# A change to a kernel

A Trainium2 kernel in raw Bass. Each change is traced through the code before it is run; then its result is given, and at the end why.

## The inputs

From the reference program:

~~~python
D_MODEL = 1024
BATCH = 1
SEQ = 256
DEPTH = 2
N_A_LAYERS = DEPTH // 2
N_B_LAYERS = DEPTH - N_A_LAYERS
HEAD_DIM = 64
RWKV_HEADS = D_MODEL // HEAD_DIM
DECAY_LORA = 64
AAA_LORA = 64
GATE_LORA = 160
ATTN_HEADS = D_MODEL // HEAD_DIM
KV_HEADS = 4
GROUP = ATTN_HEADS // KV_HEADS
WINDOW = 128
BLOCK = 128
D_FF = 2816
CONV_WIDTH = 3
RMS_EPS = 1e-6
GN_EPS = 64e-5
NEG_INF = -1e30
N_MIXERS = 2
CHUNK = 128
GMLP_WIDTH = 2 * D_MODEL
GMLP_GROUPS = 8
GMLP_GROUP_DIM = GMLP_WIDTH // GMLP_GROUPS
FOX_HEAD_DIM = 64
FOX_HEADS = D_MODEL // FOX_HEAD_DIM
FOX_WIDTH = FOX_HEADS * FOX_HEAD_DIM
Q_BLOCK = 128
D_FF_2 = 4 * D_MODEL
N_GMLP = (DEPTH + 1) // 2
N_FOX = DEPTH // 2
LN_EPS = 1e-5
_drawn_inputs = setup_inputs
def setup_inputs(seed=0):
    out = dict(first_inputs(seed))
    for name, value in second_inputs(seed + 1).items():
        if name != "x":
            out[name + "_2"] = value
    return out
def setup_inputs(seed=0):
    import zlib
    import numpy as np
    out = dict(_drawn_inputs(seed))
    spreads = {}
    factors = {'w_decay1': 8.0,
     'w_decay2': 8.0,
     'sinks': 5.565,
     'conv_b': 3.408,
     'gmlp_ln_g_2': 8.0,
     'gmlp_ln_b_2': 8.0,
     'fox_q_g_2': 30.947,
     'fox_k_g_2': 33.54,
     'mix_norm_g_2': 5.824,
     'mlp_norm_g_2': 3.805}
    for name, (base, spread) in spreads.items():
        noise = np.random.default_rng([zlib.crc32(name.encode()), seed]).standard_normal(out[name].shape)
        drawn = base * np.exp(spread * noise) if base else spread * noise
        out[name] = __import__('jax').numpy.asarray(drawn.astype(out[name].dtype))
    for name, factor in factors.items():
        out[name] = (out[name] * factor).astype(out[name].dtype)
    return out
~~~

## The kernel

This version passes the check below. Parts that the changes do not touch are left out, as marked.

~~~python
from contextlib import ExitStack
import concourse.bass as bass
from concourse import mybir
ACT = mybir.ActivationFunctionType
ALU = mybir.AluOpType
F32 = mybir.dt.float32
F32R = mybir.dt.float32r
AXX = mybir.AxisListType.X
P = 128
T = 256
NT = T // P
D = 1024
# ... lines 13 to 21 left out
RAW, RING = 6, 3
# ... lines 23 to 97 left out
def build(nc, A, out):
# ... lines 99 to 105 left out
    with ExitStack() as ctx:
# ... lines 107 to 113 left out
        uhi = sb("uhi", [P, RING, 1024], F32R)
# ... lines 115 to 122 left out
        ident = sb("ident", [P, P])
# ... lines 124 to 133 left out
        def S(off, n=2048):
            return sc_[:, off:off + n]
        def bank(b, n=512, off=0):
            return ps[:, 512 * b + off:512 * b + off + n]
# ... lines 138 to 237 left out
        hi_done = sem("hi_done")
        lo_done = sem("lo_done")
        unit_done = sem("unit_done")
# ... lines 241 to 374 left out
        def ring_of(m):
            if m not in O_AHEAD:
                return uhi[:, m % RING, :], ulo[:, m % RING, :]
            e = O_AHEAD.index(m)
            return [b[:, 4 * e:4 * e + 4, :].rearrange("p f t -> p (f t)") for b in (xm_hi, xm_lo)]
        def ring_unit(buf, m, n):
            r = ring_of(m)[0 if buf is uhi else 1]
            return r if kind(n) == "D" else r.rearrange("p (k c) -> p k c", c=128)
        def split_hi(act, m, i=None):
# ... lines 384 to 393 left out
            nc.scalar.activation(ring_unit(uhi, m, n), raw_unit(n, j), ACT.Copy).then_inc(hi_done, 1)
        def split_lo(dve, m, i=None):
# ... lines 396 to 400 left out
            nc.vector.tensor_tensor(ring_unit(ulo, m, n), raw_unit(n, j),
                                    ring_unit(uhi, m, n).bitcast(F32), ALU.subtract).then_inc(lo_done, 1)
# ... lines 403 to 409 left out
        def mm(o, l, r, start, stop):
            return nc.tensor.matmul(o, l, r, start=start, stop=stop, skip_group_check=True)
        def u_unit(pe, m, o, mhi, mlo, i=None):
            u = 0 if i is None else 12 * i
            pe.wait_ge(lo_done, u + m + 1)
            for k in range(NF):
                wh, wl = (b[:, m % RING, 128 * k:128 * k + 128] for b in (uhi, ulo))
# ... lines 417 to 420 left out
        def u_units_first(pe, m, outs, mhi, mlo, n0, hi_split, lo_split):
            w = [[b[:, (m + j) % RING, :].rearrange("p (k c) -> p k c", c=128) for b in (uhi, ulo)] for j in range(len(outs))]
# ... lines 423 to 435 left out
        def d_unit(pe, m, lhi, llo, first, final, i=None, base=0, n0=None):
            u = 0 if i is None else 12 * i
            pe.wait_ge(lo_done, u + m + 1)
            wh, wl = uhi[:, m % RING, :], ulo[:, m % RING, :]
# ... lines 440 to 460 left out
        def d_last_pair(pe, m, lhi, llo, base=0):
            def products(tok, j, half, final):
                t, c = slice(P * tok, P * tok + P), slice(512 * half, 512 * half + 512)
                wh, wl = uhi[:, (m + j) % RING, c], ulo[:, (m + j) % RING, c]
# ... lines 465 to 491 left out
        def _(sp):
# ... lines 493 to 587 left out
        def _(pool):
# ... lines 589 to 608 left out
            nc.gpsimd.memset(ident[:, :], 0.0)
# ... lines 610 to 614 left out
            keep(ident[:, :], [[-1, P]], 0, 1, ALU.not_equal, 1.0)
# ... lines 616 to 638 left out
            step(nc.gpsimd.memset(causal[:, :], 1.0))
            nc.gpsimd.memset(bones[0:64, 0:64], 1.0)
            step(nc.gpsimd.memset(bones[64:128, 64:128], 1.0))
            keep(causal[:, :], [[1, P]], 0, -1)
            for k in (0, 1):
                keep(blocks[:, k, :], [[1, P]], -1, -1)
            keep(blocks[:, 1, :].rearrange("p (b r) -> p b r", r=16), [[-16, 8], [0, 16]], 0, 1)
            keep(blocks[:, 2, :].rearrange("p (b r) -> p b r", r=16), [[16, 8], [0, 16]], -1, -1)
            for h in range(2):
                r = slice(64 * h, 64 * h + 64)
                nc.gpsimd.tensor_copy(tm[r, 0, :], causal[r, r])
                nc.gpsimd.tensor_copy(tm[r, 1:4, :], blocks[r, 0:3, r])
                last = nc.gpsimd.tensor_copy(tm[r, 4, :], ident[r, r])
            step(last)
            pool.sem_inc(built, 1)
            pool.wait_ge(tr_done, 4)
            head_selectors()
            pool.sem_inc(heads_built, 1)
            def row(dst, src, s):
                n = src.shape[-1]
                pool.dma_start(dst, src.to_broadcast([P, n])).then_inc(s, 16)
            g = A["norm_g"]
            row(gb[:, 2, :], A["gn_b"][0:1, :], gb_in[2])
            pool.wait_ge(gnb_done, 2)
            row(gb[:, 2, :], A["gn_g"][0:1, :], gb_in[2])
            pool.wait_ge(tr_done, 4 * 2)
            row(gb[:, 0, :], g[0, 1:2, :], gb_in[0])
            pool.wait_ge(x_ready, 1)
            row(gb[:, 1, :], g[0, 3:4, :], gb_in[1])
            row(gb[:, 0, :], g[1, 1:2, :], gb_in[0])
            row(gb[:, 2, :], g[1, 3:4, :], gb_in[2])
            pool.wait_ge(tr_done, 4 * 3)
            kz = S(W_KZ).rearrange("p (g u t) -> p g u t", u=2, t=T)
            step(nc.gpsimd.memset(kz[0:64, :, 1, :], 0.0))
            step(nc.gpsimd.memset(kz[64:128, :, 0, :], 0.0))
            pool.sem_inc(kz_built, 1)
            step(nc.gpsimd.memset(S(AT_MASK, 384), 0.0))
            for o in (0, 256):
                keep(S(AT_MASK + o, P), [[-1, P]], 0, 1, fill=-1e30)
            keep(S(AT_MASK + 128, P), [[1, P]], -1, -1, fill=-1e30)
            pool.dma_start(S(AT_SINK, H), A["sinks"][0:1, :].to_broadcast([P, H])).then_inc(aux_in, 16)
            pool.sem_inc(mask_done, 1)
            pool.wait_ge(x_ready, 3)
            pool.dma_start(S(G_W, 1024).rearrange("p (g s) -> p g s", s=P),
                           A["gmlp_w_s_2"][0].rearrange("g t s -> t g s")).then_inc(aux_in, 16)
            pool.dma_start(S(G_BS, 1024), A["gmlp_b_s_2"].rearrange("a g t -> a (g t)").to_broadcast([P, 1024]))\
                .then_inc(aux_in, 16)
            pool.dma_start(S(G_LG, 2048), A["gmlp_ln_g_2"][0:1, :].to_broadcast([P, 2048])).then_inc(aux_in, 16)
            pool.dma_start(S(G_LB, 2048), A["gmlp_ln_b_2"][0:1, :].to_broadcast([P, 2048])).then_inc(aux_in, 16)
            pool.wait_ge(tr_done, 4 * 7)
            pool.dma_start(S(F_WF, 128).rearrange("p (k h) -> p k h", h=H),
                           A["fox_w_in_2"][0].rearrange("(k p) c -> p k c", p=P)[:, :, 4096:4112])\
                .then_inc(aux_in, 16)
            bf = A["fox_b_f_2"].rearrange("a (j u) -> u j a", u=2)
            for u in range(2):
                pool.dma_start(S(F_BF, 1)[8 * u:8 * u + 8, :], bf[u], allow_slow_non_contiguous=True)\
                    .then_inc(aux_in, 16)
            pool.wait_ge(aux_in, 16 * 8)
            nc.gpsimd.tensor_copy(S(F_WP, 128).rearrange("p (k u j) -> p k u j", u=2, j=8),
                                  S(F_WF, 128).rearrange("p (k j u) -> p k u j", u=2, j=8)).then_inc(wf_done, 1)
            pool.wait_ge(wf_done, 1)
            qz, kz = fox_z(F_QZ), fox_z(F_KZ)
            for z, fill in ((kz, 0.0), (qz, 1.0)):
                if fill:
                    pool.wait_ge(tr_done, 4 * 8)
                step(nc.gpsimd.memset(z[0:64, :, 1, :], fill))
                step(nc.gpsimd.memset(z[64:128, :, 0, :], fill))
            pool.sem_inc(kz_built, 1)
            step(nc.gpsimd.memset(S(AT_MASK, 384), 0.0))
            for o in (0, 256):
                keep(S(AT_MASK + o, P), [[-1, P]], 0, 1, fill=-3e38)
            pool.sem_inc(mask_done, 1)
            pool.wait_ge(cum_done, 1)
            for u in range(2):
                pool.dma_start(kz[64 * (1 - u):64 * (1 - u) + 1, :, u, :],
                               S(F_CUM, T)[8 * u:8 * u + 8, :]).then_inc(cum_in, 16)
        @block.tensor
        def _(pe):
            def gated_transposes(tok, b):
                for f in range(4):
# ... lines 719 to 725 stand in the diff
                            pe.wait_ge(xs_done, 5 * n + XS_PIECES.index((tok, b)) + 1)
                        for f in range(2):
                            c = (2 * b + f) * P
                            last = nc.tensor.transpose(bank(b, P, T * f + P * tok), xs[:, tok, c:c + P], ident[:, :])
                        if tok == 1:
                            last.then_inc(tr_done, 1)
            def proj(name, q0, mhi, mlo, pairs=4, n0=None, hi_split=xhi_done, lo_split=xlo_done, between=None,
                     last=None):
                m0 = unit0(at[name])
                for q in range(pairs):
                    if q == 3 and last is not None:
                        last()
                    if q == 1 and between is not None:
                        between()
                    if q0 + q >= 4:
                        pe.wait_ge(proj_done, q0 + q - 3)
                    outs = [bank(4 + (q0 + q) % 4, T, T * j) for j in range(2)]
                    if n0 == 0 and q == 0:
                        u_units_first(pe, m0, outs[0:1], mhi, mlo, n0, hi_split, lo_split)
                        u_unit(pe, m0 + 1, outs[1], mhi, mlo)
                        continue
                    if n0 is not None and q == 0:
                        u_units_first(pe, m0, outs, mhi, mlo, n0, hi_split, lo_split)
                        continue
                    for j in range(2):
                        u_unit(pe, m0 + 2 * q + j, outs[j], mhi, mlo)
            def vectors(groups, b):
                for k, g in enumerate(groups):
                    rows = VEC_ROWS[g]
                    last = nc.tensor.transpose(bank(b, rows, P * k), stg[0:rows, g, :], ident[0:rows, 0:rows])
                last.then_inc(vec_ps, 1)
            def head_sums(sq, b):
                for e in range(2):
                    for i in range(4):
                        last = mm(bank(b, T)[32 * i:32 * i + 32, :], head_cols[:, 2 * i + e, :], sq[:, 2 * i + e, :],
                                  e == 0, e == 1)
                last.then_inc(fsum_ps, 1)
            def spread(row, b0, done):
                for t in range(2):
                    for i in range(4):
                        r = slice(32 * i, 32 * i + 32)
                        last = mm(bank(b0 + i, T, T * t), head_rows[r, 2 * i + t, :], row[r, :], True, True)
                        if t == 1:
                            last.then_inc(done, 1)
            pe.wait_ge(built, 1)
            pe.wait_ge(gains_in, 32)
            vectors([0], 4)
            norm(0)
            l1a, l2, l1g = (raw[:, n % RAW, :] for n in special[0:3])
            pe.wait_ge(landed[special[0] % RAW], landed_at(special[0]))
            for k in range(NF):
                if k == 0:
                    pe.wait_ge(hT_done, 2)
                pe.wait_ge(hT_done, k + 1)
                mm(bank(7, T), l1a[:, 128 * k:128 * k + 128], hT[:, k, 1:T + 1], k == 0, False)
            for k in range(NF):
                if k == 0:
                    pe.wait_ge(lw_done, 1)
                if k % 2 == 0:
                    pe.wait_ge(xx_done, k // 2 + 1)
                last = mm(bank(7, T), l1a[:, 1024 + 128 * k:1152 + 128 * k], f3(S(S_X))[:, k, :], False, k == NF - 1)
            last.then_inc(lora_ps, 2)
            pe.wait_ge(consts_in, 16 * NCONST)
            vectors([1, 2, 3, 4], 2)
            def before_last_r():
                pe.wait_ge(lora_done, 2)
            proj("r", 0, xn_hi, xn_lo, n0=0, hi_split=rhi_done, lo_split=rlo_done, last=before_last_r)
            pe.wait_ge(landed[special[1] % RAW], landed_at(special[1]))
            for q in range(4):
                pe.wait_ge(proj_done, q + 1)
                if q == 2:
                    pe.wait_ge(vec_done, 2)
                for t in range(2):
                    f = 2 * q + t
                    for j, done in enumerate((lora2_ps, lora2a_ps)):
                        hj = slice(64 * j, 64 * j + 64)
                        last = mm(bank(4 * (1 - j) + q, T, T * t), l2[hj, P * f:P * f + P], lh[hj, :], True, True)
                        if t == 1:
                            last.then_inc(done, 1)
            pe.wait_ge(landed[special[2] % RAW], landed_at(special[2]))
# ... lines 806 to 840 left out
            def core(name, i, g):
# ... lines 842 to 894 left out
                elif name == "tok":
                    for q in range(2):
                        for j in range(4):
                            last = nc.tensor.transpose(o[q][:, P * j:P * j + P],
                                                       (bt, kt_)[g][:, 4 * q + j, P * i:P * i + P], ident[:, :])
# ... lines 900 to 1039 left out
            for e in range(4):
                pe.wait_ge(lo_done, m + e + 1)
                wh, wl = (b[:, (m + e) % RING, :].rearrange("p (k c) -> p k c", c=512) for b in (uhi, ulo))
# ... lines 1043 to 1055 left out
            def swa_keys():
# ... lines 1057 to 1059 left out
                for b in range(2):
                    for g in range(2):
                        for tok in range(NT):
                            last = nc.tensor.transpose(bank(b, P, T * g + P * tok), kdup[:, tok, 2 * b + g, :],
                                                       ident[:, :])
# ... lines 1065 to 1067 left out
            def attention(a, name, q, k, v):
                N0 = 16 * a
                def half_transposes(s, tok):
                    pe.wait_ge(att_on, 4 * a + 2 * s + 2)
                    for b in range(2):
                        for f in range(2):
                            c = (4 * s + 2 * b + f) * P
                            last = nc.tensor.transpose(bank(2 * s + b, P, T * f + P * tok), xs[:, tok, c:c + P],
                                                       ident[:, :])
                        if tok == 1:
                            last.then_inc(att_ot, 1)
                for h in range(H + 3):
# ... lines 1080 to 1086 left out
                    if 2 <= h < H + 2:
# ... lines 1088 to 1092 left out
                        for c in (0, 128, 256):
                            last = nc.tensor.transpose(o[:, c:c + 128], att_P(h - 2)[:, c:c + 128], ident[:, :])
# ... lines 1095 to 1131 left out
            for g in range(NPG):
                last = nc.tensor.transpose(bank(6 + g // 4, P, P * (g % 4)), S(G_W, 1024)[:, P * g:P * g + P],
                                           ident[:, :])
# ... lines 1135 to 1223 left out
            def head_transposes(which, b0):
                pe.wait_ge(fn_done, 2 * which + 2)
                for b in range(4):
                    for f in range(2):
                        for tok in range(NT):
                            c = (2 * b + f) * P
                            last = nc.tensor.transpose(bank(b0 + b, P, T * f + P * tok), xs[:, tok, c:c + P],
                                                       ident[:, :])
# ... lines 1232 to 1256 left out
        def _(act):
# ... lines 1258 to 1699 left out
        def _(dve):
# ... lines 1701 to 2336 left out
~~~

## The check

Each version is built for the chip and then run in the instruction-level simulator with its race detector on. The run must end, and the outputs must be finite and agree with the reference within bounds. A version can fail by a data race, a semaphore race, a deadlock, NaN or inf, wrong values, a read of memory that it has not written, or a refusal by the build. The simulator fills memory that was never written with NaN and refuses most reads of bytes that still belong to an earlier tile.

## Change 1, to the kernel above

~~~diff
--- before.py
+++ after.py
@@ -719,7 +719,10 @@
                     c = (4 * b + f) * P
                     last = nc.tensor.transpose(bank(b, P, P * f), YG[:, tok, c:c + P], ident[:, :])
                 last.then_inc(tr_done, 1)
+            WARM_BANK = (None, 3, 7, 3, 7, 3, 7, 3, 7)
             def norm(n):
+                for _ in range((0, 14, 14, 14, 14, 6, 6, 6, 6)[n] if n < 8 else 0):
+                    mm(bank(WARM_BANK[n]), uhi[:, 0, 0:128], uhi[:, 0, 0:512], True, True)
                 for tok in range(NT):
                     for b in range(4):
                         if (tok, b) in XS_PIECES:
~~~

### Trace

1. The diff has one hunk, with two parts.
   - It adds `WARM_BANK = (None, 3, 7, 3, 7, 3, 7, 3, 7)`, a Python tuple.
   - At the head of `norm(n)`, before the `tok`/`b` loops, it adds 0 matmuls for n = 0, 14 for n = 1..4, 6 for n = 5..7, and 0 for n = 8. Each writes `bank(3)` or `bank(7)` in full and reads `uhi[:, 0, 0:128]` and `uhi[:, 0, 0:512]`. No wait or increment is added.

2. Trips by hand. At n = 0 the range is empty, so `bank(None)` is never formed. At n = 1 there are 14 matmuls into bank 3, at n = 2 there are 14 into bank 7, at n = 5 there are 6 into bank 3, and at n = 7 there are 6 into bank 3. At n = 8 the conditional gives 0. Tuple index 7 exists, so no index error arises.

3. Legality. `uhi` is `[P, RING, 1024]` in F32R. The stationary slice is [128, 128] and the moving slice [128, 512]. The output is 512 fp32 elements, 2048 bytes, from column 512*3 or 512*7: exactly one bank. The Trainium skill's PSUM page allows one matmul output of up to one bank. Both operands have one dtype and start at partition 0. This closes.

4. Are the operand bytes written before the first read? Unit m = 0 sits in slot 0 % 3 = 0 unless it is in `O_AHEAD`. `proj("r", 0, ..., n0=0)` comes after `norm(0)` and consumes ring units through `u_units_first` and `u_unit`, the latter with `pe.wait_ge(lo_done, u + m + 1)`. The lo split reads `ring_unit(uhi, m, n)`, so its completion implies that uhi was filled. By n = 1, slot 0 holds finite data. Junk products stay in PSUM, so no NaN follows from this.

5. Do the junk values damage results? `start=True` overwrites and leaves bits set in that bank. The norm transposes into banks 0..3 are fp32 and come later on the same queue. For bank 7, `proj` groups in banks 4..7 begin anew. The Trainium skill says a `first_mm` matmul clears the bank's bits, so junk does not persist under groups started that way. The printed `mm` passes `start` through, and `vectors`, `proj` and `spread` begin fresh.

6. Is bank 3 or 7 still being read by ScalarE or VectorE when the warm matmul starts? The norm's own transposes wait on `xs_done`, but the new matmuls stand before that wait. Alternating 3 and 7 fits a pattern of output projections in one half of PSUM and down projections in the other. The last bank readers would then have fed splits that PE already awaited. The lines that fix the last readers are left out, so this place stays open.

7. Is slot 0 of `uhi` stable while PE reads it? Its writer is ScalarE: `nc.scalar.activation(ring_unit(uhi, m, n), raw_unit(n, j), ACT.Copy).then_inc(hi_done, 1)`. That writes slot `m % RING`, with RING = 3. The wait before it is left out, but `unit_done` exists for releasing units, and it is signalled by the matmuls that consumed the slot.

8. Follow it around `norm(1)`. Suppose the mixer's last ring units are m-1, m, m+1, one of which has slot 0. When PE finishes that unit, the release counts up. The warm matmuls come after it on PE's queue and raise nothing. ScalarE may then split the next unit of the same slot while 14 matmuls of 512 columns still read it. The release signal was given before those reads, so it cannot cover them.

9. Could another edge order the refill after the reads? Matmuls and transposes complete in program order, so a ScalarE wait on this norm's `tr_done` would cover them. That works only if every refill of slot 0 stands after such a wait in ScalarE's program. A three-deep weight ring exists to split weights ahead. `u_units_first` takes separate `hi_split` and `lo_split` arguments for the activations, and it expects weight units ready when the first activation piece arrives. Any three consecutive ring units include slot 0. Units split during the norm hit it at one of the seven norms, since slot 0 is fixed while m moves. ScalarE's order is left out, so this remains likely rather than shown.

10. Deadlock and semaphore counts. No semaphore is touched, PE's queue has no new wait, and all thresholds are unchanged. This closes.

11. Weighing. Legality, first write and counts close. The riskiest access is the unguarded read of `uhi[:, 0, :]`, because no printed line orders it before ScalarE's next split into slot 0. The unwaited write to bank 3 or 7 is second. Both point to a data race, and finite weights make NaN unlikely. A pass would need every refill of slot 0 to follow `tr_done`. The forecast is a race between PE's read and the ring refill.

Verdict before the run: it fails with a data race (chance of passing: 30 in 100).

### Result

The version failed with a data race.

~~~text
RaceCondition: Single-core race (core 0)
WRITE(uhi) without proper synchronization with prior op READ(uhi) which is PE instruction #1964, but this WRITE is only synchronized with PE instructions through #1950.
Prior Instruction I-3097 :  PE Matmult out=[dt.float32@ps_set+1536:[[4096, 128], [1, 512]]] in=[dt.float32r@uhi_set:[[3072, 128], [1, 512]], dt.float32r@uhi_set:[[3072, 128], [1, 128]]] start_tensor_calc=True stop_tensor_calc=True tile_size=(128, 128) tile_position=(0, 0) 
Current Instruction I-9582 : ACT Activation wait:S[unit_done]>=31 out=[dt.float32r@uhi_set:[[3072, 128], [1, 1024]]] in=[dt.float32@raw_set+8320:[[12288, 128], [256, 8], [1, 128]], 0, 1, 0] func=ActivationFunctionType.Copy  update:S[hi_done]++1
~~~

## Trying a fix

Step 8 found it: PE #1964 reads `uhi` slot 0 into bank 3 (offset 1536), while I-9582, which waits for `unit_done` >= 31, refills that slot synchronized with PE only through #1950. The 14-instruction gap equals the warm count. `ident`, fixed since `built`, supplies operands outside the ring.

~~~diff
--- before.py
+++ after.py
@@ -723,5 +723,5 @@
             def norm(n):
                 for _ in range((0, 14, 14, 14, 14, 6, 6, 6, 6)[n] if n < 8 else 0):
-                    mm(bank(WARM_BANK[n]), uhi[:, 0, 0:128], uhi[:, 0, 0:512], True, True)
+                    mm(bank(WARM_BANK[n], P), ident[:, :], ident[:, :], True, True)
                 for tok in range(NT):
                     for b in range(4):
~~~

PE waits for `built` before any norm, and no printed line rewrites `ident` later, so its reads have no later writer to race with. Both operands are F32, and 128 columns stay inside one bank. The counts, banks and semaphores are unchanged. The remaining risk is an unordered reader of bank 3 or 7 at a later norm, hidden because the run stopped at the ring; the alternation of banks makes that less likely. Chance of passing: 77 in 100.

The patched version passed the check.

The run confirms that operands outside the ring end the race; it was not run on a chip. The patch cures the fault and adds no wait. It gives up three quarters of each filler matmul's columns, 128 in place of 512. That `ident` is F32 rests on the left-out `sb`. The filler still writes bank 3 or 7 ahead of the `xs_done` wait; the check accepts that order.

## Why change 1 failed

The deciding rule is the race detector's: a write must be ordered after every earlier read of the same bytes. Before the change, no such read followed the release.

On a chip this pair would tear only a throwaway product. Bank 3 is then rewritten by the norm's four 128-column transposes, and the ACT write is unaffected. By the printed code only the checker objects (not run).

The trace in hindsight. The trace's forecast was right, and step 8 decided it. Steps 7, 8 and 9 inferred the release and ACT's order from left-out lines; the message's `wait:S[unit_done]>=31` settles that for this refill. Step 6 guessed at the last readers of banks 3 and 7. The patched version still writes those banks, 128 columns instead of 512, and the simulator accepts it. By the Trainium skill's PSUM page a collision goes by bank and quadrant, so 128 columns instead of 512 would not avoid one. Step 9's claim about one of seven norms was a guess; bank 3 with 14 matmuls leaves n = 1 or 3. Its claim that any three consecutive ring units include slot 0 need not hold around units in `O_AHEAD`, which `ring_of` puts in other buffers. Steps 9 and 11 were too strict in asking for `tr_done`: a wait in ACT before the refill on the increment of any PE matmul or transpose that comes after the filler matmuls would order the refill after their reads.

To carry over. When a change adds a read of a recycled buffer, such as a filler matmul's read of a weight ring, check that the wait before the next write of those bytes covers the new read too. A release signalled before that read does not cover it; a constant such as `ident`, already waited for, has no later writer to race.
